# A change to a kernel

A Trainium2 kernel in Tile. Each change is traced through the code before it is run; then its result is given, and at the end why.

## The inputs

From the reference program:

~~~python
D_MODEL = 2048
BATCH = 1
SEQ = 256
DEPTH = 1
MIX_WIDTH = D_MODEL
ATTN_WIDTH = MIX_WIDTH // 2
CONV_WIDTH = MIX_WIDTH - ATTN_WIDTH
HEAD_DIM = 128
N_HEADS = ATTN_WIDTH // HEAD_DIM
CONV_GROUP = 128
N_CONV_GROUPS = CONV_WIDTH // CONV_GROUP
CONV_K = 3
IN_WIDTH = 3 * ATTN_WIDTH + 3 * CONV_WIDTH
MOBA_BLOCK = 256
MOBA_TOPK = 3
Q_CHUNK = 32
D_FF = 5632
FFN_CONV_K = 3
EPS = 1e-6
NEG_INF = -1e30
kernel_name = "hybrid_moba_shortconv_convffn_block"
_drawn_inputs = setup_inputs
def setup_inputs(seed: int = 0) -> dict:
    key = jax.random.key(seed)
    ks = jax.random.split(key, 20)
    f32 = jnp.float32
    nrm = lambda k, shape, s: jax.random.normal(k, shape, f32) * s
    gain = lambda k, shape: 1.0 + 0.02 * jax.random.normal(k, shape, f32)
    return {
        "x": jax.random.normal(ks[0], (BATCH, SEQ, D_MODEL), f32),
        "c": jax.random.normal(ks[1], (BATCH, D_MODEL), f32),
        "w_ada": nrm(ks[2], (DEPTH, D_MODEL, 6 * D_MODEL), 0.5 * D_MODEL ** -0.5),
        "b_ada": nrm(ks[3], (DEPTH, 6 * D_MODEL), 0.02),
        "norm1_g": gain(ks[4], (DEPTH, D_MODEL)),
        "w_in": nrm(ks[5], (DEPTH, D_MODEL, IN_WIDTH), D_MODEL ** -0.5),
        "q_norm_g": gain(ks[6], (DEPTH, HEAD_DIM)),
        "k_norm_g": gain(ks[7], (DEPTH, HEAD_DIM)),
        "conv_w": nrm(ks[8], (DEPTH, CONV_K, CONV_WIDTH), CONV_K ** -0.5),
        "conv_b": nrm(ks[9], (DEPTH, CONV_WIDTH), 0.02),
        "attn_out_g": gain(ks[10], (DEPTH, ATTN_WIDTH)),
        "conv_out_g": gain(ks[11], (DEPTH, CONV_WIDTH)),
        "w_out": nrm(ks[12], (DEPTH, MIX_WIDTH, D_MODEL), MIX_WIDTH ** -0.5),
        "norm2_g": gain(ks[13], (DEPTH, D_MODEL)),
        "w_ffn_up": nrm(ks[14], (DEPTH, D_MODEL, 2 * D_FF), D_MODEL ** -0.5),
        "ffn_conv_w": nrm(ks[15], (DEPTH, FFN_CONV_K, 2 * D_FF), FFN_CONV_K ** -0.5),
        "ffn_conv_b": nrm(ks[16], (DEPTH, 2 * D_FF), 0.02),
        "w_ffn_down": nrm(ks[17], (DEPTH, D_FF, D_MODEL), D_FF ** -0.5),
    }
def setup_inputs(seed=0):
    import zlib
    import numpy as np
    out = dict(_drawn_inputs(seed))
    spreads = {}
    factors = {'norm1_g': 7.366,
     'q_norm_g': 8.0,
     'k_norm_g': 8.0,
     'conv_b': 8.0,
     'attn_out_g': 8.0,
     'conv_out_g': 8.0,
     'norm2_g': 8.0,
     'ffn_conv_b': 8.0}
    for name, (base, spread) in spreads.items():
        noise = np.random.default_rng([zlib.crc32(name.encode()), seed]).standard_normal(out[name].shape)
        drawn = base * np.exp(spread * noise) if base else spread * noise
        out[name] = __import__('jax').numpy.asarray(drawn.astype(out[name].dtype))
    for name, factor in factors.items():
        out[name] = (out[name] * factor).astype(out[name].dtype)
    return out
~~~

## The kernel

This version passes the check below. Parts that the changes do not touch are left out, as marked.

~~~python
from contextlib import ExitStack
import concourse.bass as bass
import concourse.tile as tile
from concourse import mybir
from concourse.masks import make_identity
from concourse._compat import with_exitstack
F32 = mybir.dt.float32
F32R = mybir.dt.float32r
AF = mybir.ActivationFunctionType
ALU = mybir.AluOpType
AX = mybir.AxisListType
P = 128
D = 2048
S = 256
NK = D // P
ATT = 1024
HD = 128
NH = 8
DFF = 5632
EPS = 1e-6
SCALE = HD ** -0.5
# ... lines 22 to 39 stand in the diff
         [1, 2, 256, True, 1, 2], [4, 8, 512, False, 64, 8], [3, 0, 1024, False, 46, 10]],
 'bufs': [42, 6, 6, 3, 3],
 'turns': [['c', 0, 2], ['v', 0, 2], ['g', 0, 2], ['x', 0, 2], ['q', 0, 2], ['q', 2, 4], ['c', 2, 4], ['k', 0, 4],
           ['g', 2, 4], ['x', 2, 4], ['x', 4, 8], ['v', 2, 4], ['g1', 4, 8], ['k1', 4, 8], ['v0', 4, 8], ['c', 4, 8],
           ['g0', 4, 8], ['v1', 4, 8], ['q1', 4, 8], ['q0', 4, 16], ['k0', 4, 8], ['k0', 8, 16], ['v0', 8, 16],
           ['q1', 8, 12], ['q1', 12, 16], ['k1', 8, 16], ['v1', 8, 16], ['c0', 8, 16], ['x0', 8, 16], ['g0', 8, 16],
           ['x1', 8, 16], ['c1', 8, 16], ['g1', 8, 16]],
 'fill': [[3, 12]],
 'fill_at': [0, 14, 11],
 'tr3': 0,
 'keep': {},
 'taps': [1, 2, 22],
 'sslag': 1,
 'split': 8,
 'heads': [2, 8, 8, 4, 5, 5, 4, 4],
 'head_steps': [1, 1, 2, 3, 5],
 'conv': [[1, 3, 3, 3, 5, 8, 8, 8], [1, 2, 3, 2, 2, 3, 5, 5]],
 'qk': [[3, 5], [3, 7]],
 'norms': [52, 55],
# ... lines 59 to 72 stand in the diff
         'qk_norm': 0,
         'out_norm': 0,
         'cols': -1,
         'conv_q': 0,
         'att_q': -1,
         'up_gate': 2,
         'hold_a': 2,
         'spread': 1,
         'conv_m': 0,
         'ffn_cols': 0,
         'h_chunks': 1,
         'evac_a': 2,
         'evac_down': 0,
         'conv_p': 1,
         'up_conv': 2,
         'att_p': 0,
         'ss_part': 0,
         'up_sum': -1,
         'sq_out': -1,
         'att_s': -1,
         'tr_out': 1,
         'evac': 1,
         'qk_stat': 2,
         'load_x': 1,
         'att_t': 0,
         'att_o': 2,
         'gate_down': -1,
         'conv_g': 2,
         'conv_c': -1,
         'evac_in': 0,
         'qk_root': 0,
         'evac_out': -1,
         'bias': -1,
         'add_bias': -1,
         'up_silu': 2,
         'ss_cols': -1,
         'sum_rows': 1,
         'evac_sum': -1,
         'join_load': 1,
         'join_sum': 2},
 'up0': [[1, 2, 4], [0, 3, 4], [0, 2, 2], [0, 1, 3], [2, 2, 4], [2, 4, 6]],
 'la': 2,
 'near': 3,
# ... lines 116 to 122 stand in the diff
 'h_lag': 0,
# ... lines 124 to 133 stand in the diff
    tc: tile.TileContext,
    x, c, w_ada, b_ada, norm1_g, w_in, q_norm_g, k_norm_g, conv_w, conv_b,
    attn_out_g, conv_out_g, w_out, norm2_g, w_up, fcw, fcb, w_down, out,
):
    nc = tc.nc
    mm = nc.tensor.matmul
    act = nc.scalar.activation
    V = nc.vector
    const = ctx.enter_context(tc.tile_pool(name="const", bufs=1))
    sb = ctx.enter_context(tc.tile_pool(name="sb", bufs=1))
    ps = ctx.enter_context(tc.tile_pool(name="ps", bufs=1, space=bass.MemoryType.PSUM))
    ctx.enter_context(tc.manual_schedule())
    def bank(name):
        return ps.tile([P, 512], F32, tag="b", bufs=8, name=name)
    N_T2K, N_T1K, N_RAW, N_HL, N_T4K = CFG["bufs"]
    def t2k(name, dt=F32):
        return sb.tile([P, 512], dt, tag="t2k", bufs=N_T2K, name=name)
    def t1k(name, dt=F32):
        return sb.tile([P, 256], dt, tag="t1k", bufs=N_T1K, name=name)
    def small(n, name):
        return sb.tile([P, n], F32, tag="small", bufs=16, name=name, padded_shape=[P, 32])
    def t4k(name, dt=F32):
        return sb.tile([P, 1024], dt, tag="t4k", bufs=N_T4K, name=name)
    def rows(t, srcs, queue):
        at = 0
# ... lines 159 to 181 left out
    def to_cols(v, n, name):
# ... lines 183 to 185 left out
        act(t, p[:, :n], AF.Copy)
# ... lines 187 to 189 left out
        V.tensor_scalar(m, ss, scale, EPS, op0=ALU.mult, op1=ALU.add)
# ... lines 191 to 193 left out
        V.reciprocal(out=r, in_=t)
        V.scalar_tensor_tensor(out=t, in0=r, scalar=-0.5, in1=r, op0=ALU.mult, op1=ALU.mult)
        V.tensor_tensor(out=t, in0=t, in1=m, op=ALU.mult)
        V.scalar_tensor_tensor(out=r, in0=t, scalar=1.5, in1=r, op0=ALU.add, op1=ALU.mult)
# ... lines 198 to 202 left out
    def load_next():
        if not pending:
            return
        issue, key = pending.pop(0)
# ... lines 207 to 209 left out
        t = sb.tile([P, 4, 512], F32, tag="raw", bufs=N_RAW, name="raw")
        issue(t)
        ready.append((key, t))
    def take(key):
        n = [k for k, _ in ready].index(key)
        return ready.pop(n)[1]
# ... lines 216 to 230 left out
    held = []
    def weight_sums(n):
        t = take(("w", n))
        V.tensor_tensor(out=t[:, 1::2], in0=t[:, 1:3], in1=t[:, 3:4].to_broadcast([P, 2, 512]), op=ALU.add)
        V.tensor_tensor(out=t[:, 2], in0=t[:, 1], in1=t[:, 2], op=ALU.add)
        V.tensor_tensor(out=t[:, 0], in0=t[:, 0], in1=t[:, 2], op=ALU.add)
        held.append(t)
    def split_hi(i, gate=None):
        half = slots[i][1]
        t = held.pop(0) if half == "B" else take(("w", i))
        n = {"A": 3, "B": 4}.get(half, half)
        if gate is not None:
            w = t[:, :n]
            V.tensor_tensor(out=w, in0=w, in1=gB[gate].unsqueeze(1).to_broadcast([P, n, 512]), op=ALU.mult)
        hi = sb.tile([P, 4, 512], F32R, tag="hi", bufs=N_HL, name="hi")
        act(hi[:, :n], t[:, :n], AF.Copy)
        halfway.append((t, hi, n))
    def split_lo():
        t, hi, n = halfway.pop(0)
        lo = sb.tile([P, 4, 512], F32R, tag="lo", bufs=N_HL, name="lo")
        V.tensor_tensor(out=lo[:, :n], in0=t[:, :n], in1=hi[:, :n].bitcast(F32), op=ALU.subtract)
        splits.append((hi, lo))
        load_next()
    csil = const.tile([P, NK], F32, name="csil")
    crep = const.tile([P, NK, 32], F32, name="crep")
    A1 = const.tile([P, NK], F32, name="A1")
    B1 = const.tile([P, NK], F32, name="B1")
    A2 = const.tile([P, NK], F32, name="A2")
    B2 = const.tile([P, NK], F32, name="B2")
    class Ada:
        def __init__(self, part, c0, n, pe):
            self.part, self.c0, self.n, self.pe = part, c0, n, pe
            self.rows = 2048 // n
            self.tiles = NK // self.rows
# ... lines 265 to 274 left out
        def home(self):
            what = f"ada{self.part}_{self.c0}"
            self.acc = sb.tile([P, 4, 512], F32, tag="raw", bufs=N_RAW, name=what).rearrange("p a b -> p (a b)")
# ... lines 278 to 282 left out
        def consume(self, r):
            t = self.view(take((self, r)))
            if r == 0 and self.acc is None:
                what = f"ada{self.part}_{self.c0}"
                self.acc = (bank(what) if self.pe else t4k(what) if self.n > 512 else t2k(what))[:, :self.n]
            for j in range(self.rows):
# ... lines 289 to 294 left out
                elif i == 0 and self.n <= 1024:
# ... lines 296 to 300 left out
        def gate(self):
            return self.part in (G1, G2)
        def evac(self):
            if self.pe:
                ev = t2k(f"adae{self.part}_{self.c0}")[:, :self.n]
                act(ev, self.acc, AF.Copy)
                self.acc = ev
        def sum_rows(self):
# ... lines 309 to 313 left out
            r = t2k(f"adar{self.part}")
            act(r, p, AF.Copy)
# ... lines 316 to 323 left out
        def cols(self, bare=False):
            m = self.nch
            z = small(8, "adaz")[:, :m]
            for h in range(0, m, 4):
                n = min(4, m - h)
                p = bank(f"adac{self.part}_{self.c0}")
# ... lines 330 to 335 left out
                else:
                    for k in range(n):
                        act(self.acc[:, (h + k) * P:(h + k + 1) * P], p[:, k * P:(k + 1) * P], AF.Copy,
                            accum_out=z[:, h + k:h + k + 1])
            done.update((self.part, self.c0 + k) for k in range(m))
            b = bcol[:, self.part * NK + self.c0:self.part * NK + self.c0 + m]
# ... lines 342 to 346 left out
            else:
                A, g = (A1, g1n) if self.part == SC1 else (A2, gain["n2"])
                V.scalar_tensor_tensor(out=z, in0=z, scalar=1.0, in1=b, op0=ALU.add, op1=ALU.add)
                V.tensor_tensor(out=A[:, s], in0=z, in1=g[:, s], op=ALU.mult)
    gsum = nc.dram_tensor("gate_sums", (2, D), F32, kind="Internal").ap()
    gB = {}
    slots, tasks, extra = [], {}, {}
    def at(i, f, *a):
        tasks.setdefault(i, []).append((CFG["cls"].get(f.__name__, 0), f, a))
# ... lines 356 to 366 left out
    def mm_tok(key, hi, lo, kts, nk, first, last, by_t=False, halves=False):
        if first:
            mainp[key] = [bank(f"m{key}{t}") for t in range(3 if halves else 2)]
        parts = [(0, 0, slice(0, 512))]
        parts += [(1, 1, slice(0, 256)), (1, 2, slice(256, 512))] if halves else [(1, 1, slice(0, 512))]
        order = [(low, k, *p) for low in (False, True) for k in range(nk) for p in parts]
        if by_t:
            order = [e for p in parts for e in order if e[3] == p[1]]
        for low, k, t, i, s in order:
            o = mainp[key][i][:, :s.stop - s.start]
            a, b = (v[:, t * P:(t + 1) * P] for v in kts[k])
            if low:
                mm(o, a, lo[:, k, s], start=False, stop=(last and k == nk - 1))
# ... lines 380 to 382 left out
    def evac_in(f):
        if in_last.get(f) == now[0]:
            done.add(f)
        for t in range(2):
            p = mainp[f][t]
            if (f, t) not in pacc:
                pacc[f, t] = t2k(f"pa_{f}{t}")
                act(pacc[f, t], p, AF.Copy)
# ... lines 391 to 404 left out
    for f, ka, kb in CFG["turns"]:
        fs, step = ((f,), 4) if f in COL else ((f + "0", f + "1"), 2)
        for g in fs:
            assert upto.get(g, 0) == ka
            upto[g] = kb
        turns += [(fs, k) for k in range(ka, kb, step)]
    assert len(upto) == 12 and set(upto.values()) == {16}
    uses = {}
    for i, (fs, _) in enumerate(turns):
        for f in fs:
            uses.setdefault(f, []).append(i)
    for i, (fs, k) in enumerate(turns):
        def near(f, d):
            u = uses[f]
            n = u.index(i) + d
            return 0 <= n < len(u) and abs(u[n] - i) <= CFG["keep"].get(f, CFG["near"])
        def go(hi, lo, fs=fs, k=k, new=[not near(f, -1) for f in fs], end=[not near(f, 1) for f in fs]):
            m = 4 // len(fs)
            for h, f in enumerate(fs):
                mm_tok(f, hi[:, h::len(fs)], lo[:, h::len(fs)], [hT[k + j] for j in range(m)], m, new[h], end[h])
        def go_first(hi, lo, fs=fs, end=[not near(f, 1) for f in fs]):
            for f in fs:
                mainp[f] = [bank(f"m{f}{t}") for t in range(2)]
            for low in (False, True):
                for k in range(2):
                    for h, f in enumerate(fs):
                        for v in hT[k][:1 if low else 2]:
                            for t in range(2):
                                mm(mainp[f][t], v[:, t * P:(t + 1) * P], (lo if low else hi)[:, 2 * k + h],
                                   start=k == 0 and not low and v is hT[k][0], stop=low and k == 1 and end[0])
        slots.append((pair_load(k, fs[0]) if len(fs) == 2 else w_load(w_in, k, 4, [(COL[fs[0]] * 512, 512)]), 4,
                      go if i else go_first))
        for f in fs:
            if not near(f, 1):
                at(len(slots), evac_in, f)
            if i == uses[f][-1]:
                in_last[f] = len(slots)
    N_IN = len(slots)
# ... lines 443 to 446 left out
    def load_x():
        for t in range(2):
            for f in range(4):
                x1[t, f] = t2k(f"x1_{t}{f}")
                nc.sync.dma_start(x1[t, f], x[0, t * P:(t + 1) * P, f * 512:(f + 1) * 512])
    def evac_a(f):
        done.add("ea")
        for t in range(2):
            y = t2k(f"y{f}{t}")
            V.scalar_tensor_tensor(out=y, in0=mainp["A", f][t], scalar=rAC["A"][:, t:t + 1], in1=gB[G1, f],
# ... lines 457 to 459 left out
    def hold_a(f):
        assert ("A", f) in done
        for t in range(2):
            ya[t, f] = t2k(f"y{f}{t}")
            act(ya[t, f], mainp["A", f][t], AF.Copy, scale=rAC["A"][:, t:t + 1])
    def evac_out(f):
        assert ("C", f) in done
# ... lines 467 to 473 left out
    def sq_out(f):
        assert f"ev{f}" in done
        done.add(f"sq{f}")
        for t in range(2):
            act(t2k("x1s"), x1[t, f], AF.Square, accum_out=ss2[:, f, t:t + 1])
    def rows_of(t, f):
        return out[0, t * P:(t + 1) * P, f * 512:(f + 1) * 512]
    def spill(f):
        assert f"sq{f}" in done and f"tr{f}" in done
        for t in range(2):
            nc.scalar.dma_start(rows_of(t, f), x1.pop((t, f)))
    def unspill(f):
        for t in range(2):
            x1[t, f] = t2k(f"x1_{t}{f}")
            nc.sync.dma_start(x1[t, f], rows_of(t, f))
    def tr_out(f):
        assert f"ev{f}" in done
        done.add(f"tr{f}")
        for h in range(2):
# ... lines 493 to 497 left out
            x1T[f * 2 + h] = t2k(f"x1T{f}{h}")
            act(x1T[f * 2 + h], p, AF.Copy)
    def ss_part():
        assert {"sq0", "sq1", "sq2"} <= done
        done.add("part")
        V.tensor_reduce(out=ss2[:, 3], in_=ss2[:, :3].rearrange("p f t -> p t f"), axis=AX.X, op=ALU.add)
        V.tensor_scalar(ss2[:, 3], ss2[:, 3], 1.0 / D, EPS, op0=ALU.mult, op1=ALU.add)
        act(small(2, "pre"), ss2[:, 3], AF.Sqrt)
    seq = [(g, part, k) for part, k0 in (("A", 0), ("C", 8)) for k in (k0, k0 + 4) for g in (0, 1)]
    seq += [(g, part, k) for g in (2, 3) for part, k0 in (("A", 0), ("C", 8)) for k in (k0, k0 + 4)]
    for n, (f, part, k) in enumerate(seq):
        def go(hi, lo, part=part, f=f, k=k, tf=n == len(seq) - 1):
# ... lines 510 to 512 left out
        slots.append((w_load(w_out, k, 4, [(f * 512, 512)]), 4, go))
        i = len(slots)
        if f < 3 and k == 4:
            at(i + CFG["hold"][f], hold_a, f)
        elif f < 3 and k == 12:
# ... lines 518 to 520 left out
        elif f == 3 and k == 4:
            at(i, evac_a, f)
            at(i + CFG["part"], ss_part)
    N_OUT = len(slots)
    h2T, gT, zp = {}, {}, {}
    nrm = {}
    def evac_c(f):
        assert "ea" in done and "part" in done
# ... lines 529 to 531 left out
        y = [t2k(f"z{f}{t}") for t in range(2)]
        def one(t, s, i):
# ... lines 534 to 539 left out
            act(t2k("x1s")[:, s], x1[t, f][:, s], AF.Square, accum_out=q[:, i:i + 1])
# ... lines 541 to 557 left out
    def norm2():
        assert {"tr0", "tr1", "ev3"} <= done
# ... lines 560 to 567 left out
        ks = list(range(cut[0]))
        h2_chunks(ks[:2], p[:, :256])
        act(rB[0], p[:, :256], AF.Copy)
# ... lines 571 to 574 left out
    def h2_chunks(ks, rB):
        assert all((part, c) in done for part in (SC2, SH2) for c in ks)
# ... lines 577 to 579 left out
        for n in range(len(ks) + 1):
            if n < len(ks):
# ... lines 582 to 585 left out
                h2T[k] = t2k(f"h2_{k}", F32R)
                act(h2T[k][:, :256], t, AF.Identity, bias=B2[:, k:k + 1])
            if n:
                k = ks[n - 1]
                V.scalar_tensor_tensor(out=h2T[k][:, 256:], in0=ts[k], scalar=B2[:, k:k + 1],
                                       in1=h2T[k][:, :256].bitcast(F32), op0=ALU.add, op1=ALU.subtract)
        us = {}
        for n in range(len(wide) // 2 + 1):
            if n < len(wide) // 2:
                k = wide[2 * n]
                u = us[k] = t2k("h2f")
# ... lines 597 to 603 left out
                act(h[:, :, 0], pair(u), AF.Copy)
                us[k] = u, h
            if n:
                k = wide[2 * n - 2]
                u, h = us[k]
                V.tensor_tensor(out=h[:, :, 1], in0=pair(u), in1=h[:, :, 0].bitcast(F32), op=ALU.subtract)
# ... lines 610 to 618 left out
    def conv3(b, y, w, bias, i, taps):
# ... lines 620 to 622 left out
        for d in (1, 2):
# ... lines 624 to 628 left out
            else:
                z = t2k("tap")
                for j in range(2):
                    s = slice(j * 256, j * 256 + 256)
                    act(z[:, s], b[:, s], AF.Copy, scale=w[2 - d][:, i + j:i + j + 1])
                V.tensor_tensor(out=pair(y)[:, :, d:], in0=pair(z)[:, :, :256 - d], in1=pair(y)[:, :, d:], op=ALU.add)
    ub, uy = {}, {}
    def up_sum(grp, one):
        new = grp not in ub
        if one:
            if new:
                ub[grp] = [t2k(f"ub{grp}") for _ in range(2)]
            for ft in range(4):
                p, d = zp[grp][ft][:, :256], ub[grp][ft // 2][:, (ft % 2) * 256:(ft % 2) * 256 + 256]
                if new:
                    act(d, p, AF.Copy)
                else:
                    V.tensor_tensor(out=d, in0=p, in1=d, op=ALU.add)
            del zp[grp]
            return
        c = [t2k(f"ub{grp}") for _ in range(2)]
        for ft in range(4):
            act(c[ft // 2][:, (ft % 2) * 256:(ft % 2) * 256 + 256], zp[grp][ft][:, 256:], AF.Copy)
        for ft in range(4):
            d = c[ft // 2][:, (ft % 2) * 256:(ft % 2) * 256 + 256]
            V.tensor_tensor(out=d, in0=zp[grp][ft][:, :256], in1=d, op=ALU.add)
        if new:
            ub[grp] = c
        else:
            for a, b in zip(ub[grp], c):
                V.tensor_tensor(out=a, in0=a, in1=b, op=ALU.add)
        del zp[grp]
    def up_conv(grp):
        uy[grp] = [t2k(f"uy{grp}") for _ in range(2)]
        for w in range(2):
            conv3(ub[grp][w], uy[grp][w], fcols[:3], fcols[3], w * 44 + 2 * grp, CFG["taps"][1] if grp < CFG["taps"][2] else 0)
        del ub[grp]
# ... lines 666 to 700 stand in the diff
        return f >= CFG["fold"]
    def evac_down(f):
        assert f"gd{f}" in done
        for t in range(2):
            y = t2k(f"d{f}{t}")
            w = 256 if f == 3 and t == 1 else 512
            for h in range(0, 512, w):
                s = slice(h, h + w)
                p = mainp["D", f][t + h // 256]
                if fold(f):
                    V.tensor_tensor(out=y[:, s], in0=p[:, :w], in1=x1[t, f][:, s], op=ALU.add)
                else:
                    V.tensor_tensor(out=y[:, s], in0=p[:, :w], in1=gB[G2, f][:, s], op=ALU.mult)
                    V.tensor_tensor(out=y[:, s], in0=y[:, s], in1=x1[t, f][:, s], op=ALU.add)
                nc.sync.dma_start(rows_of(t, f)[:, s], y[:, s])
    def gate_down(f):
        done.add(f"gd{f}")
        for t in range(2):
            V.tensor_tensor(out=dacc[t, f], in0=dacc[t, f], in1=gB[G2, f], op=ALU.mult)
            V.tensor_tensor(out=x1[t, f], in0=dacc[t, f], in1=x1[t, f], op=ALU.add)
    scr = nc.dram_tensor("down_sums", (2, 8, P, 512), F32, kind="Internal").ap()
    begun, summed = set(), set()
    def evac_sum(seg, cp, j):
        p, y = mainp["U", seg, cp][j], t2k("pu")
        if j in CFG["unit_act"]:
            act(y, p, AF.Copy)
        else:
            V.tensor_copy(y, p)
        if (cp, j) in summed:
            nc.gpsimd.dma_start(scr[cp, j], y, accum_op=ALU.add)
        else:
            nc.gpsimd.dma_start(scr[cp, j], y)
        summed.add((cp, j))
    joined = {}
    def join_load(cp):
        joined[cp] = [t2k("ju") if (cp, j) in summed else None for j in range(8)]
        for j, y in enumerate(joined[cp]):
            if y is not None:
                nc.sync.dma_start(y, scr[cp, j])
    def join_sum(cp):
        p2, q3, p1, q4, q7, q6, q5, x22 = joined.pop(cp)
        sub, add = ALU.subtract, ALU.add
        if p1 is not None:
# ... lines 744 to 746 left out
            if x22 is None:
# ... lines 748 to 750 left out
        for t, n, y in ((0, 0, p2), (0, 1, q3), (1, 0, q4), (1, 1, x22)):
            dacc[t, 2 * cp + n] = y
    STD = {(0, 0): 0, (0, 1): 1, (1, 0): 3, (1, 1): 7}
    USE = {"s": (0, 1, 3, 7), "A": (0, 1, 2), "B": (3, 4, 5, 6)}
    def down_std(seg, cp, grp, ends):
        def go(hi, lo):
            for low in (False, True):
                for k in range(2):
                    for n in range(2):
                        for t in range(2):
                            j = STD[t, n]
                            key = seg, cp, j
                            a, b = (v[:, t * P:(t + 1) * P] for v in gT[2 * grp + k])
                            if low:
                                mm(bank_of(key), a, lo[:, 2 * k + n], start=False, stop=j in ends and k == 1)
                            else:
                                mm(bank_of(key), a, hi[:, 2 * k + n], start=key not in begun, stop=False)
                                begun.add(key)
                                mm(bank_of(key), b, hi[:, 2 * k + n], start=False, stop=False)
        return go
    def down_unit(seg, cp, grp, half, ends):
        def go(hi, lo):
            st = (gU if half == "B" else gA)[grp]
            for low in (False, True):
                for n, j in enumerate(USE[half]):
                    key, (a, b) = (seg, cp, j), st[n]
                    if low:
                        mm(bank_of(key), a, lo[:, n], start=False, stop=j in ends)
                    else:
                        mm(bank_of(key), a, hi[:, n], start=key not in begun, stop=False)
                        begun.add(key)
                        mm(bank_of(key), b, hi[:, n], start=False, stop=False)
        return go
    def bank_of(key):
        seg, cp, j = key
        m = mainp.setdefault(("U", seg, cp), {})
# ... lines 787 to 793 stand in the diff
                w = w_down[0, :, cp * 1024:(cp + 1) * 1024]
                nc.sync.dma_start(t[:, :2].rearrange("p a b -> p (a b)"), w[2 * grp * P:(2 * grp + 1) * P])
                nc.sync.dma_start(t[:, 2], w[(2 * grp + 1) * P:(2 * grp + 2) * P, :512])
                return
            nc.sync.dma_start(t.rearrange("p (k h) f -> p k (h f)", k=2),
                              w_down[0, 2 * grp * P:(2 * grp + 2) * P, cp * 1024:(cp + 1) * 1024]
                              .rearrange("(k p) f -> p k f", p=P))
        return issue
    cut = [CFG["split"]]
    UP_SLOTS, LATE = [], set()
    def up_slots(grp, ka, kb, one, hold, between=lambda n: None):
        for k in range(ka, kb, 4):
# ... lines 806 to 813 stand in the diff
                            o, a = zp[grp][ft][:, :256], slice(ft * P, (ft + 1) * P)
                            for w, v in ((hi, 0), (hi, 1), (lo, 0)):
                                mm(o, w[:, j, a], h2T[k + j][:, v * 256:v * 256 + 256],
                                   start=begins and j == 0 and w is hi and not v,
                                   stop=ends and j == 3 and w is lo)
                    return
                wide = [e + (1,) for e in order]
                low = [e + (0,) for e in order]
                if begins and ends:
                    run = wide[:4] + low + wide[4:]
                elif begins or not ends and k // 4 % 2 == 0:
                    run = wide + low
                else:
                    run = low + wide
                for j, ft, w in run:
                    if w:
                        mm(zp[grp][ft], hi[:, j, ft * P:(ft + 1) * P], h2T[k + j],
                           start=begins and j == 0, stop=ends and j == 3)
                    else:
                        mm(zp[grp][ft][:, :256], lo[:, j, ft * P:(ft + 1) * P], h2T[k + j][:, :256],
                           start=False, stop=False)
            UP_SLOTS.append(len(slots))
            slots.append((w_load(w_up, k, 4, [(grp * 256, 256), (DFF + grp * 256, 256)]), 4, go))
            if k + 4 == kb:
                at(len(slots), up_sum, grp, one)
            between(k // 4)
        if kb == NK:
            lag = CFG["up0"][grp] if grp < len(CFG["up0"]) else [0, 1, 1] if grp == 21 else CFG["up"]
            for n, f in zip(lag, (up_conv, up_silu, up_gate)):
# ... lines 843 to 852 stand in the diff
            for j in USE[half]:
# ... lines 854 to 866 stand in the diff
        for grp in range(*a):
            ka, kb = {"a": (0, CFG["split"]), "b": (CFG["split"], NK), "u": (0, NK)}[what]
            up_slots(grp, ka, kb, what == "a" and grp < CFG["direct"], 0)
    for f in range(4):
        at(len(slots) + CFG["gate"][f], gate_down, f)
        at(len(slots) + CFG["back"][f], unspill, f)
    for cp in range(2):
        at(len(slots) + CFG["join"][cp][0], join_load, cp)
        at(len(slots) + CFG["join"][cp][1], join_sum, cp)
    ka, kb = 2 * CFG["last"], DFF // P
    parts = []
    for f in range(0, 4, 2):
        k = ka
        for n in CFG["cut"]:
# ... lines 881 to 886 stand in the diff
            mm_tok(("D", f), hi, lo, [gT[k + j] for j in range(n)], n, k == ka, last, last, f == 3)
        if fold(f):
            gated[len(slots)] = (G2, f)
        slots.append((w_load(w_down, k, n, [(f * 512, 512)]), n, go))
        if k + n == kb:
            at(len(slots), evac_down, f)
    ready_at = {}
    def spread_loads(g, a, span, late=0):
        for r in range(g.tiles):
            s = a + (r // 2 * 2 if (g.part, g.c0) in CFG["twos"] else r) * span // g.tiles
            if g.part == G2:
                s = UP_SLOTS[CFG["gate_rows"][r]]
            extra.setdefault(s, []).append((g, r))
        at(s + 1, g.evac)
        s += late
        if g.gate():
            assert g.n == D
            at(s + CFG["slag"][g.part == G2][0], g.sum_rows)
            at(s + CFG["slag"][g.part == G2][1], g.spread)
        else:
            at(s + 2, g.cols)
        ready_at.update({(g.part, g.c0 + k): s + 2 for k in range(g.nch)})
    ada_init = [Ada(SC1, 0, 256, True), Ada(SH1, 0, 256, True)]
    def h_chunks(ks):
        assert all((part, k) in done for k in ks for part in (SC1, SH1))
        for k in ks[::2]:
            t, hi, lo = t2k("hf"), t2k(f"h{k}", F32R), t2k(f"hl{k}", F32R)
# ... lines 914 to 917 left out
            act(hi, t, AF.Copy)
            V.tensor_tensor(out=lo, in0=t, in1=hi.bitcast(F32), op=ALU.subtract)
# ... lines 920 to 926 left out
    for i, (g, r) in enumerate(fill):
# ... lines 928 to 937 left out
    for k in range(2, NK):
# ... lines 939 to 941 left out
    for k in range(cut[0], NK, 4):
# ... lines 943 to 949 left out
    def qk_stat(f):
        which, half = f[0], int(f[1])
        done.add(f + "s")
        assert f in done
        for t in range(2):
            y = t2k("sqj")
# ... lines 956 to 962 left out
    def qk_root(half):
        assert f"q{half}s" in done and f"k{half}s" in done
        rs[half] = rsqrt_a(qk_rs(half)[0], 16, 1.0 / HD)
    def qk_norm(half):
# ... lines 967 to 970 left out
        for t in range(2):
            i = col("k", t, 4 * half)
            for j in range(4):
                y = pacc[f"k{half}", t][:, j * HD:(j + 1) * HD]
                act(y, y, AF.Copy, scale=rqk[:, i + j:i + j + 1])
    att = {}
    ssC = const.tile([P, 2], F32, name="ssC")
    def att_t(h):
        assert f"qk{h // 4}" in done
        p = bank(f"at{h}")
        for i, w in enumerate("qk"):
# ... lines 982 to 985 left out
        act(qT, p[:, :256], AF.Copy, scale=gain["q"])
        act(kT, p[:, 256:], AF.Copy, scale=gain["k"])
        att[h] = [qT, kT]
    def att_s(h):
# ... lines 990 to 995 left out
        s = t2k("s")[:, :384]
        m, z = small(2, "m"), small(2, "z")
        V.reduce_max(out=m[:, 0:1], in_=p[:, :128], axis=AX.X)
        V.reduce_max(out=m[:, 1:2], in_=p[:, 128:384], axis=AX.X)
        i, j = (col("q", t, h) for t in range(2))
        V.scalar_tensor_tensor(out=m, in0=m, scalar=-1.0, in1=rqk[:, i:j + 1:j - i], op0=ALU.mult, op1=ALU.mult)
# ... lines 1002 to 1004 left out
    def att_n(h):
        s, z, _ = att[h]
        r = small(2, "r")
        V.reciprocal(out=r, in_=z)
        act(s[:, :128], s[:, :128], AF.Copy, scale=r[:, 0:1])
        act(s[:, 128:], s[:, 128:], AF.Copy, scale=r[:, 1:2])
        att[h] = (s,)
    def att_p(h):
# ... lines 1013 to 1016 left out
        pt = t2k("pt")[:, :384]
        act(pt, p[:, :384], AF.Copy)
        att[h] = pt, None, None, None
    def att_o(h):
        assert f"v{h // 4}" in done
        pt, *_, none = att[h]
        assert none is None and len(_) == 2
# ... lines 1024 to 1028 left out
        if not both:
            two[h // 2] = t2k("my"), t2k("sq")
        y, q = two[h // 2]
        one = slice(h % 2 * 256, h % 2 * 256 + 256)
        act(y[:, one], p[:, :256], AF.Copy, scale=gain["A"][:, h:h + 1])
        act(q[:, one], p[:, :256], AF.Square)
        if both:
            hi, lo = t2k("mixh", F32R), t2k("mixl", F32R)
            act(hi, y, AF.Copy)
            V.tensor_tensor(out=lo, in0=y, in1=hi.bitcast(F32), op=ALU.subtract)
            for j, s in enumerate((slice(0, 256), slice(256, 512))):
                mixT[h // 2 * 2 + j] = hi[:, s], lo[:, s]
    sums, two = {}, {}
    def ss_cols(w):
# ... lines 1043 to 1048 left out
        V.tensor_copy(ssA if w == "A" else ssC, p[:, :2])
        done.add("ss" + w)
    def add_square(w, q, first, last):
# ... lines 1052 to 1054 left out
        V.tensor_tensor(out=sums[w], in0=sums[w], in1=q, op=ALU.add)
        if last:
# ... lines 1057 to 1060 left out
    def att_q(h):
        assert h % 2 and h in mixT and h - 1 in mixT
        done.update((f"ss{h - 1}", f"ss{h}"))
        add_square("A", two[h // 2][1], len([1 for g in range(8) if f"ss{g}" in done]) == 2,
                   all(f"ss{g}" in done for g in range(8)))
    def out_norm(w, s):
        assert "ss" + w in done
# ... lines 1068 to 1070 left out
    for half in range(2):
# ... lines 1072 to 1077 left out
        for j in range(4):
            h = 4 * half + j
            for i, f in zip([0] + CFG["head_steps"], (att_t, att_s, att_n, att_p, att_o, att_q)):
                if f is not att_q:
                    at(n + CFG["heads"][h] + i, f, h)
                elif j % 2:
                    at(n + max(CFG["heads"][h - 1:h + 1]) + i, f, h)
    at(CFG["norms"][0], out_norm, "A", ssA)
    cv, cq = {}, {}
    def conv_p(half):
        assert f"c{half}" in done and f"x{half}" in done
# ... lines 1089 to 1099 left out
    def conv_c(half, h):
        assert f"p{half}" in done
        p, c = t2k("cp"), t2k("cv")
        act(p, tr_tok(f"c{half}", h), AF.Copy)
# ... lines 1104 to 1106 left out
    def conv_g(half, h):
        assert f"g{half}" in done
        done.add(f"gm{half}{h}")
        V.tensor_tensor(out=cv[half, h], in0=tr_tok(f"g{half}", h), in1=cv[half, h], op=ALU.mult)
    def conv_m(half, h):
        assert f"gm{half}{h}" in done
        c = cv.pop((half, h))
        hi, lo, y = t2k("mixh", F32R), t2k("mixl", F32R), t2k("my")
        for k in range(2):
            i, s = 4 * half + 2 * h + k, slice(k * 256, (k + 1) * 256)
            act(y[:, s], c[:, s], AF.Copy, scale=gain["C"][:, i:i + 1])
            mixT[8 + i] = hi[:, s], lo[:, s]
        act(hi, y, AF.Copy)
        act(c, c, AF.Square)
        V.tensor_tensor(out=lo, in0=y, in1=hi.bitcast(F32), op=ALU.subtract)
        cq[half, h] = c
    def conv_q(half):
        done.add(f"cq{half}")
        for h in range(2):
            add_square("C", cq.pop((half, h)), half == 0 and h == 0, half == 1 and h == 1)
    for half in range(2):
        xl, gl = max(in_last[f"x{half}"], in_last[f"c{half}"]), in_last[f"g{half}"]
        o = CFG["conv"][half]
        at(xl + o[0], conv_p, half)
        at(xl + o[1], conv_c, half, 0)
        at(xl + o[2], conv_c, half, 1)
        at(gl + o[3], conv_g, half, 0)
        at(gl + o[4], conv_g, half, 1)
        at(gl + o[5], conv_m, half, 0)
        at(gl + o[6], conv_m, half, 1)
        at(gl + o[7], conv_q, half)
    at(CFG["norms"][1], out_norm, "C", ssC)
# ... lines 1139 to 1151 stand in the diff
            want(e[1])
        if e[0] == "w":
            want(slots[e[1]][0], e)
        else:
            want(e[1].want(e[2]), e[1:])
    xr = []
    for t in range(2):
        r = sb.tile([P, 4, 512], F32, tag="hi", bufs=N_HL, name="xr").rearrange("p a b -> p (a b)")
        nc.sync.dma_start(r, x[0, t * P:(t + 1) * P, :])
        xr.append(r)
    for _ in range(N_RAW):
        load_next()
    ccol = to_cols(vc, 16, "ccol")
    act(csil, ccol, AF.Silu)
    V.tensor_copy(crep, csil.unsqueeze(2).to_broadcast([P, NK, 32]))
    s2 = small(2, "n1t")
    junk = sb.tile([P, 4, 512], F32, tag="lo", bufs=N_HL, name="j1").rearrange("p a b -> p (a b)")
    for t in range(2):
        act(junk, xr[t], AF.Square, accum_out=s2[:, t:t + 1])
    xnT, xnP = {}, {}
    def xn_tr(*js, ts=(0, 1)):
        for t in ts:
# ... lines 1174 to 1184 left out
    rsqrt(r1, s2, 2, 1.0 / D)
# ... lines 1186 to 1192 left out
    act(rT, pr[:, :256], AF.Copy)
    def xn_norm(*js):
        for j in js:
            xnT[j] = t2k(f"xnT{j}")
            V.tensor_tensor(out=xnT[j].rearrange("p (k t) -> p k t", k=2), in0=xnP.pop(j).rearrange("p (k t) -> p k t", k=2),
# ... lines 1198 to 1210 left out
    hi, lo = (sb.tile([P, 4, 512], F32R, tag=g, bufs=N_HL, name=g) for g in ("hi", "lo"))
    parts = [(slice(2 * k, 2 * k + 2), t1k("hf"), t2k(f"h{k}", F32R)) for k in range(2)]
    b1 = SH1 * NK
    for k, (s, h, hk) in enumerate(parts):
# ... lines 1215 to 1217 left out
    s = parts[0][0]
    if CFG["first_hi"]:
        V.tensor_copy(hi[:, s], w[:, s])
    else:
        act(hi[:, s], w[:, s], AF.Copy)
    z, _ = ada_init[1].cols(True)
    for k, (s, h, hk) in enumerate(parts):
        act(hT[k][0], h, AF.Identity, bias=z[:, k:k + 1])
        if not k:
            act(hi[:, parts[1][0]], w[:, parts[1][0]], AF.Copy)
    for k, (s, h, hk) in enumerate(parts):
        V.scalar_tensor_tensor(out=hT[k][1], in0=h, scalar=z[:, k:k + 1], in1=hT[k][0].bitcast(F32),
                               op0=ALU.add, op1=ALU.subtract)
    for s, _, _ in parts:
        V.tensor_tensor(out=lo[:, s], in0=w[:, s], in1=hi[:, s].bitcast(F32), op=ALU.subtract)
    splits.append((hi, lo))
    load_next()
    split_hi(1)
    split_lo()
    vecs = []
    def load_v():
        v1, vf = t1k("v1")[:, :P], t2k("vf")
        rows(v1, [(by_p(norm2_g[0]), 16), (conv_w[0].rearrange("k (r p) -> (k r) p", p=P), 24),
                  (by_p(conv_b[0]), 8), (by_p(attn_out_g[0]), 8), (by_p(conv_out_g[0]), 8),
                  (q_norm_g, 1), (k_norm_g, 1)], nc.gpsimd)
        vecs.append(v1)
        for k, src in enumerate((fcw[0, 0], fcw[0, 1], fcw[0, 2], fcb[0])):
            vecs.append(vf[:, k * P:(k + 1) * P])
            rows(vecs[-1], [(by_p(src), 88)], nc.gpsimd)
    fcols, gain = [], {}
    def ffn_cols():
        v1c = to_cols(vecs[0], 66, "v1c")
        gain.update(n2=v1c[:, 0:16], cw=[v1c[:, 16 + 8 * k:24 + 8 * k] for k in range(3)], cb=v1c[:, 40:48],
                    A=v1c[:, 48:56], C=v1c[:, 56:64], q=v1c[:, 64:65], k=v1c[:, 65:66])
        for k, v in enumerate(vecs[1:]):
            fcols.append(to_cols(v, 88, f"fc{k}"))
# ... lines 1254 to 1275 stand in the diff
        hi, lo = splits.pop(0)
# ... lines 1277 to 1286 stand in the diff
_INS = ['x', 'c', 'w_ada', 'b_ada', 'norm1_g', 'w_in', 'q_norm_g', 'k_norm_g', 'conv_w', 'conv_b',
        'attn_out_g', 'conv_out_g', 'w_out', 'norm2_g', 'w_ffn_up', 'ffn_conv_w', 'ffn_conv_b',
        'w_ffn_down']
_OUTS = [((1, 256, 2048), 'float32')]
def kernel(**inputs):
    import numpy as _np
    import concourse.bacc as _bacc
    import concourse.tile as _tile
    from concourse import mybir as _mybir
    from concourse.bass_utils import run_bass_kernel_spmd as _run
    nc = _bacc.Bacc("TRN2", target_bir_lowering=False, num_devices=1)
    arrays, args = {}, []
    for name in _INS:
        a = _np.ascontiguousarray(inputs[name])
        arrays[f"in_{name}_dram"] = a
        args.append(nc.dram_tensor(f"in_{name}_dram", a.shape, _mybir.dt.from_np(a.dtype), kind="ExternalInput").ap())
    for i, (shape, dtype) in enumerate(_OUTS):
        dt = _mybir.dt.from_np(_np.dtype(dtype))
        args.append(nc.dram_tensor(f"out_{i}_dram", shape, dt, kind="ExternalOutput").ap())
    with _tile.TileContext(nc) as tc:
        tile_block(tc, *args)
    r = _run(nc, [arrays], core_ids=[0])
    got = tuple(r.results[0][f"out_{i}_dram"] for i in range(len(_OUTS)))
    return got[0]
~~~

## The check

Each version is built for the chip and then run in the instruction-level simulator with its race detector on. The run must end, and the outputs must be finite and agree with the reference within bounds. A version can fail by a data race, a semaphore race, a deadlock, NaN or inf, wrong values, a read of memory that it has not written, or a refusal by the build. The simulator fills memory that was never written with NaN and refuses most reads of bytes that still belong to an earlier tile. Tile gives a tile its slot at its first write; tiles of one tag take their slots in the order in which the code first writes them, while other ready work may be reordered; a deadlock over slots is found when the kernel is built.

## Change 1, to the kernel above

~~~diff
--- before.py
+++ after.py
@@ -22,18 +22,14 @@
 NEG = -1e30
 SH1, SC1, G1, SH2, SC2, G2 = range(6)
 CFG = {'plan': [['a', 0, 6], ['b', 0, 6],
-          ['x', [6, 7, 8, 9], [0, 1, 2, 3], [[0, 'A'], [1, 'A'], [0, 'B'], [1, 'B']],
-           [[1, 2, 3, 3], [1, 2, 3, 3], [1, 2, 3, 3], [1, 2, 3, 3]]],
-          ['x', [10, 11, 12, 13], [4, 5, 6, 7], [[0, 'A'], [1, 'A'], [0, 'B'], [1, 'B']],
-           [[1, 2, 3, 3], [1, 2, 3, 3], [1, 2, 3, 3], [1, 2, 3, 3]]],
-          ['x', [14, 15, 16, 17], [8, 9, 10, 11], [[0, 'A'], [1, 'A'], [0, 'B'], [1, 'B']],
-           [[1, 2, 3, 3], [1, 2, 3, 3], [1, 2, 3, 3], [1, 2, 3, 3]]],
-          ['x', [18, 19, 20, 21], [12, 13, 14, 15], [[0, 'A'], [1, 'A'], [0, 'B'], [1, 'B']],
-           [[1, 2, 3, 3], [1, 2, 3, 3], [1, 2, 3, 3], [1, 2, 3, 3]]]],
- 'last': 16,
- 'gate_rows': [24, 26, 28, 30, 40, 42, 44, 46, 56, 58, 60, 62, 72, 74, 76, 78],
+          ['x', [6, 7, 8, 9, 10, 11, 12, 13, 14, 15, 16, 17, 18, 19, 20, 21],
+           [[0, 1, 2, 3], [4, 5, 6, 7], [8, 9, 10, 11]], [[0, 'A'], [1, 'A'], [0, 'B'], [1, 'B']],
+           [[1, 2, 3], [1, 2, 3], [1, 2, 3], [1, 2, 3], [1, 2, 3], [1, 2, 3], [1, 2, 3], [1, 2, 3], [1, 2, 3],
+            [1, 2, 3], [1, 2, 3], [1, 2, 3], [1, 2, 3], [1, 2, 3], [1, 2, 3], [1, 2, 3]]]],
+ 'last': 12,
+ 'gate_rows': [24, 28, 32, 36, 40, 44, 48, 52, 56, 60, 64, 68, 72, 76, 80, 84],
  'unit_act': [0, 1, 2, 3, 4, 5, 6, 7],
- 'join': [[2, 3], [4, 6]],
+ 'join': [[-8, -6], [4, 6]],
  'ada': [[0, 2, 256, False, 0, 5], [2, 0, 2048, False, 26, 22], [5, 0, 2048, False, 40, 32],
          [0, 8, 512, True, 11, 12], [3, 8, 512, False, 55, 7], [4, 0, 1024, False, 23, 22], [0, 4, 512, True, 4, 6],
          [0, 12, 512, False, 17, 4], [1, 4, 512, False, 3, 7], [4, 12, 512, False, 67, 8], [1, 8, 1024, False, 9, 8],
@@ -59,14 +55,14 @@
  'x1': 47,
  'fcols': 14,
  'vload': 17,
- 'slag': [[1, 3], [4, 9]],
+ 'slag': [[1, 3], [8, 12]],
  'hold': [1, 1, 0],
  'evac': [1, 1, 1],
  'sq': [5, 8, 2],
  'tr': [4, 7, 3],
  'part': 2,
  'up': [0, 1, 3],
- 'gate': [4, 5, 8, 9],
+ 'gate': [7, 8, 14, 15],
  'cls': {'add': 2,
          'h2_rest': 1,
          'att_n': 1,
@@ -116,7 +112,7 @@
  'h2_wide': 12,
  'direct': 4,
  'spill': [8, 3],
- 'back': [1, 2, 5, 6],
+ 'back': [1, 2, 9, 10],
  'x_first': [1, 2, 3, 4, 6, 8, 9, 10, 11, 12, 13, 14, 18, 20, 21, 22, 26, 27, 30, 31, 34, 37, 42, 43, 44, 45, 47, 48,
              49, 50, 51, 53, 56, 60, 61, 62, 65, 66, 67, 69, 74, 80, 82],
  'h_act': True,
@@ -124,10 +120,11 @@
  'hi_late': [1, 2, 3, 9, 11, 12, 17, 18, 19, 20, 22, 23, 28, 30, 31, 39, 42, 44, 45, 47, 49, 51, 53, 54, 56, 57, 59,
              61, 65, 66, 70, 71, 72, 76, 77, 78, 79, 80, 82, 83],
  'first_hi': True,
- 'cut': [4, 4, 4],
+ 'cut': [4, 4, 4, 4, 4],
  'fold': 3,
  'twos': [],
- 'part_lead': [2, 2]}
+ 'part_lead': [4, 3, 2],
+ 'far': None}
 @with_exitstack
 def tile_block(
     ctx: ExitStack,
@@ -666,35 +663,35 @@
     def up_silu(grp):
         act(uy[grp][0], uy[grp][0], AF.Silu)
     gW, gS, gA, gU = {}, {}, {}, {}
-    def part_a(grp):
-        g, q = gW.pop(grp), t2k(f"gs{grp}")
+    def part_s(grp):
+        g, q = gW[grp], t2k(f"gs{grp}")
         gv, qv = (v.rearrange("p (b t) -> p b t", b=4) for v in (g, q))
         V.tensor_tensor(out=qv[:, :2], in0=gv[:, 1:3], in1=gv[:, 3:4].to_broadcast([P, 2, P]), op=ALU.subtract)
         V.tensor_tensor(out=qv[:, 2], in0=gv[:, 2], in1=qv[:, 0], op=ALU.add)
         V.tensor_tensor(out=gv[:, 3], in0=gv[:, 0], in1=qv[:, 2], op=ALU.subtract)
         act(qv[:, 3], gv[:, 1], AF.Copy)
         gS[grp] = q
-        a12, _, a11, s4 = split_gate(g, grp)
-        gA[grp] = a12, s4, a11
-    def part_b(grp):
-        s1, s3, s2, a22 = split_gate(gS.pop(grp), grp)
-        gU[grp] = a22, s3, s2, s1
-    def split_gate(g, grp):
-        hi, lo = t2k(f"gh{grp}", F32R), t2k(f"gl{grp}", F32R)
-        act(hi, g, AF.Copy)
+    rounded = {}
+    def part_hi(grp, half):
+        g = gS[grp] if half == "B" else gW[grp]
+        rounded[grp] = t2k(f"gh{grp}", F32R)
+        act(rounded[grp], g, AF.Copy)
+    def part_lo(grp, half):
+        g = gS.pop(grp) if half == "B" else gW.pop(grp)
+        hi, lo = rounded.pop(grp), t2k(f"gl{grp}", F32R)
         V.tensor_tensor(out=lo, in0=g, in1=hi.bitcast(F32), op=ALU.subtract)
-        return [(hi[:, j * P:(j + 1) * P], lo[:, j * P:(j + 1) * P]) for j in range(4)]
+        v = [(hi[:, j * P:(j + 1) * P], lo[:, j * P:(j + 1) * P]) for j in range(4)]
+        if half == "A":
+            gA[grp] = v[0], v[3], v[2]
+        elif half == "B":
+            gU[grp] = v[3], v[1], v[2], v[0]
+        else:
+            for j in range(2):
+                gT[2 * grp + j] = (hi[:, j * 256:(j + 1) * 256], lo[:, j * 256:(j + 1) * 256])
     def up_gate(grp):
         g, u = uy.pop(grp)
         V.tensor_tensor(out=g, in0=g, in1=u, op=ALU.mult)
-        if grp in UNITS:
-            gW[grp] = g
-            return
-        hi, lo = t2k(f"gh{grp}", F32R), t2k(f"gl{grp}", F32R)
-        act(hi, g, AF.Copy)
-        V.tensor_tensor(out=lo, in0=g, in1=hi.bitcast(F32), op=ALU.subtract)
-        for j in range(2):
-            gT[2 * grp + j] = (hi[:, j * 256:(j + 1) * 256], lo[:, j * 256:(j + 1) * 256])
+        gW[grp] = g
     dacc = {}
     gated = {}
     def fold(f):
@@ -787,7 +784,7 @@
         if j not in m:
             m[j] = bank(f"u{j}")
         return m[j]
-    UNITS = {grp for ph in CFG["plan"] if ph[0] == "x" for grp in ph[2]}
+    UNITS = {grp for ph in CFG["plan"] if ph[0] == "x" for batch in ph[2] for grp in batch}
     def pair_w(grp, cp, half=None):
         def issue(t):
             if half == "A":
@@ -806,8 +803,10 @@
             def go(hi, lo, k=k):
                 if k == ka:
                     zp[grp] = [bank(f"z{grp}_{ft}") for ft in range(4)]
+                begins, ends = k == ka, k + 4 == kb
                 order = [(j, ft) for j in range(4) for ft in range(4)]
-                begins, ends = k == ka, k + 4 == kb
+                if kb - ka == NK and (begins or ends):
+                    order = [(j, ft) for ft in range(4) for j in range(4)]
                 if one:
                     for j in range(4):
                         for ft in range(4):
@@ -843,10 +842,12 @@
                 at(UP_SLOTS[-1] + 1 + hold + n, f, grp)
     def half_slot(seg, cp, half, grp, end):
         n = len(slots)
-        if half == "A" and not cp:
-            at(n - CFG["part_lead"][0], part_a, grp)
-        elif half == "B" and not cp:
-            at(n - CFG["part_lead"][1], part_b, grp)
+        if not cp:
+            ls, lh, ll = CFG["part_lead"]
+            if half == "A":
+                at(n - ls, part_s, grp)
+            at(n - lh, part_hi, grp, half)
+            at(n - ll, part_lo, grp, half)
         slots.append((pair_w(grp, cp, half), half, down_unit(seg, cp, grp, half, USE[half] if end else ())))
         if end:
             LATE.add(len(slots))
@@ -854,13 +855,14 @@
                 at(len(slots), evac_sum, seg, cp, j)
     for n, (what, *a) in enumerate(CFG["plan"]):
         if what == "x":
-            ups, batch, sets, places = a
-            todo = [(cp, half, grp, grp == batch[-1]) for cp, half in sets for grp in batch]
+            ups, batches, sets, places = a
+            todo = [(b, cp, half, grp, grp == batch[-1]) for b, batch in enumerate(batches)
+                    for cp, half in sets for grp in batch]
             for i, grp in enumerate(ups):
                 def between(k):
                     for m in range(places[i].count(k)):
-                        cp, half, b, end = todo.pop(0)
-                        half_slot(n, cp, half, b, end)
+                        if todo:
+                            half_slot(*todo.pop(0))
                 up_slots(grp, 0, NK, False, 0, between)
             assert not todo
             continue
@@ -881,6 +883,12 @@
             parts += [(f, k, n), (f + 1, k, n)]
             k += n
         assert k == kb
+    LAST0 = len(slots)
+    for grp in range(CFG["last"], DFF // P // 2):
+        n = len(slots) + next(i for i, (f, k, m) in enumerate(parts) if k <= 2 * grp < k + m)
+        ls, lh, ll = CFG["part_lead"]
+        at(n - lh, part_hi, grp, "s")
+        at(n - ll, part_lo, grp, "s")
     for f, k, n in parts:
         def go(hi, lo, f=f, k=k, n=n):
             last = k + n == kb
@@ -1139,13 +1147,17 @@
     at(CFG["x1"], load_x)
     LA = CFG["la"]
     consume = []
+    FAR = CFG["far"]
+    def ahead(i):
+        a, b = (n + LA + (FAR is not None and n > FAR) for n in (i, i + 1))
+        return [n for n in range(a, b) if n < len(slots)]
     steps = [("a", g, r) for g in ada_init for r in range(g.tiles)]
     consume += steps + [("w", 0), ("w", 1)]
     for i in range(len(slots)):
         if i == N_OUT:
             consume += [("a", g, r) for g, r in fill_a + fill_b]
         e = [("a", g, r) for g, r in extra.get(i, [])]
-        w = [("w", i + LA)] if i + LA < len(slots) else []
+        w = [("w", n) for n in ahead(i)]
         consume += e + w if i in CFG["x_first"] else w + e
     for e in consume:
         if e[0] == "a" and e[2] == 0 and e[1].n > 1024:
@@ -1254,22 +1266,23 @@
     at(CFG["vload"], load_v)
     at(CFG["vload"] + CFG["fcols"], ffn_cols)
     for i in range(len(slots)):
-        more = i + LA < len(slots)
         hi_late = i == N_OUT or i in CFG["hi_late"] or i in LATE
         last = i in CFG["x_first"]
-        if more and not hi_late and not last:
-            split_hi(i + LA, gated.get(i + LA))
+        if not hi_late and not last:
+            for n in ahead(i):
+                split_hi(n, gated.get(n))
         now[0] = i
         todo = sorted(tasks.pop(i, []), key=lambda e: e[0])
         for c, f, a in todo:
             if c < 2:
                 f(*a)
-        if more and hi_late and not last:
-            split_hi(i + LA, gated.get(i + LA))
-        if more and not last:
-            split_lo()
-            if i + LA + 1 < len(slots) and slots[i + LA + 1][1] == "B":
-                weight_sums(i + LA + 1)
+        if not last:
+            for n in ahead(i):
+                if hi_late:
+                    split_hi(n, gated.get(n))
+                split_lo()
+                if n + 1 < len(slots) and slots[n + 1][1] == "B":
+                    weight_sums(n + 1)
         for c, f, a in todo:
             if c == 2:
                 f(*a)
@@ -1277,10 +1290,11 @@
         slots[i][2](hi, lo)
         for g, r in extra.get(i, []):
             g.consume(r)
-        if more and last:
-            split_hi(i + LA, gated.get(i + LA))
-            split_lo()
-            assert i + LA + 1 >= len(slots) or slots[i + LA + 1][1] != "B"
+        if last:
+            for n in ahead(i):
+                split_hi(n, gated.get(n))
+                split_lo()
+                assert n + 1 >= len(slots) or slots[n + 1][1] != "B"
     for i in sorted(tasks):
         for _, f, a in sorted(tasks[i], key=lambda e: e[0]):
             f(*a)
~~~

### Trace

1. Diff in order:
 - `plan`: one `x` phase, 16 up groups, three batches, places `[1, 2, 3]`.
 - `last` 16 to 12; `gate_rows`, `join`, `slag`, `gate`, `back`, `cut`, `part_lead` move; `far` is None.
 - `part_a`/`part_b`/`split_gate` become `part_s`/`part_hi`/`part_lo`; `up_gate` only leaves `gW`. Tag t2k, 42 slots.
 - `UNITS` flattens batches. `order` becomes ft-major in first and last up slots (PSUM zp banks).
 - `half_slot` schedules the new parts; `todo` carries the batch number as `seg` (U banks).
 - The last phase schedules `part_hi`/`part_lo` with "s".
 - `ahead(i)` replaces `i + LA` (raw, hi, lo tags).

2. Slot numbers. The input projection is 2048 x 6144 weights at 4 x 128 x 512 per slot: 48 slots; w_out adds 16, so N_OUT = 64. Phase a is 64..75, b is 76..87. Each x group g has 4 up slots at 88+7g+{0,1,3,5} and 3 half slots at offsets {2,4,6}; 16 groups reach slot 199. The last phase has k 24..44, `cut` 5 x 4 = 20, so `assert k == kb` holds; 4 x 5 = 20 slots, 200..219. `todo` has 3 x 4 x 4 = 48 entries against 16 x 3 places, so `assert not todo` holds.

3. Is every `gW` present when `part_s` reads it? Half slot m=0 is at 90, so `part_s(0)` runs at 86. Group 0 ends phase b at 77 and its lag is 4: gate at 82. Group 1: gate 84, `part_s` 88. Group 2: 84 against 90. Group 3: 87 against 93. Group 4 (m=16, slot 127): gate 90. Group 7: last up slot 100, gate 104, `part_s` after 127. Group 11: last up slot 128, gate 132; m=35 is slot 171. All present.

4. Do the operands keep their meaning? Old A gave `a12, _, a11, s4` and stored `a12, s4, a11`, which is v[0], v[3], v[2]. Old B stored `a22, s3, s2, s1`, which is v[3], v[1], v[2], v[0]. The new lines agree. `part_s` reads gv[:,3] before overwriting it, and `part_hi` A is one slot later, so it rounds the updated tile. `rounded[grp]` is popped by `lo` a slot after `hi`, long before the B use. `gS` survives until the B `part_lo`. Only `cp == 0` schedules parts, and cp 1 reads the same gA/gU. Closed.

5. Standard groups. Parts index: groups 12,13 use n=200 (hi 197, lo 198); 20,21 use n=208 (hi 205, lo 206). Group 21's last up slot is 198, lag [0,1,1], gate at 200. Group 20's gate is 195. `gT` exists before slots 200 and 208.

6. PSUM accumulation. With ft-major order, `start=begins and j == 0` still fires once per ft, on its first matmul; at k=0 `run = wide + low`, so the low matmuls add to bits already set. At k=12 the run is low then wide, and j=3 is the last matmul of each ft, carrying stop. The Trainium skill's PSUM page says the first matmul clears the bits of the bank it writes; each ft owns its own bank, so no other group is cleared. U keys are (batch, cp, j), each starting fresh through `begun`.

7. Can eight banks run out? zp 4 plus set B 4 is exactly 8. Set cp0 A ends m=3 (slot 97), evacuation at 98, next set starts at 99. Set cp1 A ends at 106, evacuation 107; B starts at 108, where `up_sum` of class -1 first drains the zp. B ends m=11 at 115; at 116 `evac_sum` runs before the next zp is written. Last: m=43 at 190, evacuation 191; m=44 at 192; m=47 at 199, evacuation 200. Does the gate's `sum_rows` land inside a full window? UP_SLOTS[84] is g=15, first up slot, 193; with slag 8 it is slot 201 (any `late` is in left-out lines), where D holds 2 to 4 banks. Not full.

8. Gate order. `spread` is at 205. Readers: f=3 slots start at 211, so the gated `split_hi` is at 209; `gate_down` is at 207, 208, 214, 215. `unspill` is at 201, 202, 209, 210, before each gate. `evac_down` is at 209, 210, 219, 220, so the `gd` asserts hold.

9. `join_load(0)` at 200-8 = 192: the last cp 0 `evac_sum` is slot 191, with all of j 0..6 in `summed`, so the loads follow the accumulates in code. Both name `scr[cp, j]`, so Tile records the dependency; the DMA page's warning that a queue does not order two DMAs is met by that completion wait. cp 1: last evacuation 200, load 204, sum 206, `gate_down(2)` 214; cp 0 sums at 194 for 207.

10. t2k count at 192, the suspected deadlock. Taking h2T as 16 tiles plus gU 8, ju 8, gW 12..19 8, ub 2, uy 2 gives 44, above 42. This needs checking.

11. Correction to step 10: the wide branch writes `h[:, :, 0]` and `h[:, :, 1]` from `pair(u)`, two chunks of 512 floats, which does not fit a t2k. With `h2_wide` 12 and t4k holding 3 buffers, the reading that fits is chunks 12..15 in two larger tiles, leaving 12 t2k. The allocation line is left out. The sum becomes 12+8+8+8+2+2 = 40, plus a tap tile: 41. The `pu` tiles leave by DMA that waits on nothing later.

12. Other peaks. Slot 205: gT of 12..19 16, new hi 2, gW 2, dacc 4, ju 8, x1 4: 36. At 206 each `gl` adds one and frees one gW: 37. After `join_sum` the count falls to about 32. Near slot 132: 12 + gA 8 + gS 4 + gW 4 + conv 4 is about 32. Narrow but under 42; hidden temporaries of `join_sum` are not shown.

13. Weight pipeline. FAR None makes `ahead(i)` exactly [i+2] inside range. `x_first` ends at 82, so i+3 is at most 85 and its assert cannot meet a "B" slot. `weight_sums(i+3)` precedes the matching `held.pop`. Gate rows fall on slots 88+7r, 16 rows for 16 tiles. Closed.

14. Weighing. No wrong operand, missing producer or bank shortage was found. The riskiest new access is the eight `ju` tiles at slot 192 while gU, gW and h2T are live; the slot sum of 41 against 42 closes it, given the t4k reading. A t2k deadlock is the remaining danger, and the forecast is that the version passes.

Verdict before the run: it passes the check (chance of passing: 81 in 100).

### Result

The version passed the check.

## Why change 1 passed

A near version deadlocked:

~~~text
DeadlockException: Deadlock detected!
Tile adab5_9523 (needed by I-9524, InstMatmult from kernel.py::309) is waiting for a slot of tag 'b' of pool 'ps' (bufs=8); all of that tag's slots are held by u3_9347, u4_9350, u5_9353, u6_9356, z21_0_9370, z21_1_9371, z21_2_9372, z21_3_9373.
Tile raw_9558 (needed by I-9559, InstDMACopy from kernel.py::217) is waiting for a slot of tag 'raw' (without tag= or offset=, a tile's tag is its name) of pool 'sb' (bufs=6); all of that tag's slots are held by ada5_0_4948, raw_9407, raw_9413, raw_9461, raw_9480, raw_9536.
If the tiles on a line above must be live at the same time, raise bufs= for their tag or give some of them another tag.
[cut]
~~~

From that version to this one:

~~~diff
--- before.py
+++ after.py
@@ -56,5 +56,5 @@
  'fcols': 14,
  'vload': 17,
- 'slag': [[1, 3], [4, 9]],
+ 'slag': [[1, 3], [8, 12]],
  'hold': [1, 1, 0],
  'evac': [1, 1, 1],
@@ -63,5 +63,5 @@
  'part': 2,
  'up': [0, 1, 3],
- 'gate': [4, 5, 12, 13],
+ 'gate': [7, 8, 14, 15],
  'cls': {'add': 2,
          'h2_rest': 1,
~~~

The place most likely to break is bank tag `b` while a B set is open. `down_unit` then holds u3 to u6 and an up group holds four z banks, which is all eight.

The last x group has up slots 193, 194, 196 and 198, and half slots 195, 197 and 199. The final B set runs from 192 to 199. The last gate row falls at 193, and `at(s + CFG["slag"][g.part == G2][0], g.sum_rows)` adds the delay.

With `'slag': [[1, 3], [4, 9]]` and `late` 0 (its value is not printed), `sum_rows` comes at 197. The message shows that state: `adab5_9523` waits while u3 to u6 and z21_0 to z21_3 hold every slot. Likely the cycle closes because z21 still needs matmuls placed after `sum_rows`.

With 8 it comes at 201. `up_sum` has drained z21 at 199 and `evac_sum` the U banks at 200, and only the two D banks of slot 200 are open. `spread` moves from 202 to 205, so the first `gate_down` moves from 204 to 207, still after `gB[G2, f]` exists.

The deciding rule, eight slots of which one must be released before a ninth bank, comes from the code's `bufs=8` and the message.

On a chip. No chip run of this version is shown, and a pass in the simulator leaves that open.

The trace in hindsight. The forecast was right. Step 7 decided it: it found the full window and placed `sum_rows` at 201, outside it.

Steps 10 and 12 are false in "ju 8", and step 14 in "eight `ju` tiles". No evacuated set contains j = 7, so `join_load` makes 7, as step 9's "j 0..6" implies. Step 10's 44 becomes 43. Step 11's 40 and 41 become 39 and 40. Step 12's 36 and 37 at slots 205 and 206 become 35 and 36. Step 14's "slot sum of 41" becomes 40.

Step 11 guessed the wide h2T storage from a left-out allocation. Steps 7 and 8 rested on the unseen `late`. The pass settles the doubt about a slot deadlock, not those exact counts. Step 14 named `ju` as riskiest; the near run shows that the bank window was a real danger.

To carry over. When phases are merged so that accumulation sets and up groups fill all eight PSUM banks, place every other task that takes a bank against the slots where the sets open and are evacuated, including gate sums set by a delay.
